# Transformer layer with latent attention, state-space scan and gated feed-forward network

A Trainium2 kernel in Tile, and a series of changes to it. Each change is traced through the code, then its result is given.

The kernel runs one layer on 1024 tokens: an attention branch, a state-space branch and a gated convolution branch, the output projection with its norms, and a gated feed-forward network. Float32 operands are split into a high and a low `F32R` part, mostly by `act.copy` and a subtraction, and `mm3`, `product` and `tok` sum three matmuls per product in PSUM. Attention walks the list of `(h, g)` steps, with `scores` writing masked scores and row maxima and `AF.Exp` writing weights and row sums. The down projection walks `steps`, seven block products P1 to P7 over eleven row pairs in two chunks, with P4 of the second chunk after the loop; each iteration runs the sums listed in `before`, then `prepare_to` splits operands, mostly `LEAD` steps ahead, then the matmuls run. Tile inserts the waits and hands out the slots, and in this last part the engines named in `tc.manual_schedule` keep the order of the code.

## The inputs

The reference program's inputs, by name, type and shape:

~~~text
x: float32 [1, 1024, 1024]
positions: int32 [1, 1024]
norm_mix_pre: float32 [1, 1024]
norm_mix_post: float32 [1, 1024]
norm_ffn_pre: float32 [1, 1024]
norm_ffn_post: float32 [1, 1024]
w_in: float32 [1, 1024, 2212]
mla_q_norm: float32 [1, 256]
mla_w_q_up: float32 [1, 256, 768]
mla_kv_norm: float32 [1, 128]
mla_w_kv_up: float32 [1, 128, 1024]
sc_conv_w: float32 [1, 3, 256]
ssd_conv_w: float32 [1, 4, 768]
ssd_conv_b: float32 [1, 768]
ssd_dt_bias: float32 [1, 4]
ssd_a_log: float32 [1, 4]
ssd_d: float32 [1, 4]
ssd_norm: float32 [1, 256]
w_out: float32 [1, 1024, 1024]
ffn_w_up: float32 [1, 1024, 5632]
ffn_conv_w: float32 [1, 3, 5632]
ffn_conv_b: float32 [1, 5632]
ffn_w_down: float32 [1, 2816, 1024]
~~~

## The kernel

This version passes the check below. Parts that the changes do not touch are left out, as marked.

~~~python
import math
from contextlib import ExitStack
import concourse.bass as bass
import concourse.tile as tile
from concourse import mybir
from concourse._compat import with_exitstack
F32 = mybir.dt.float32
F32R = mybir.dt.float32r
BF16 = mybir.dt.bfloat16
I32 = mybir.dt.int32
AF = mybir.ActivationFunctionType
ALU = mybir.AluOpType
PSUM = bass.MemoryType.PSUM
DRAM = bass.MemoryType.DRAM
D = 1024
T = 1024
H = 8
NOPE = 64
ROPE = 32
QK = NOPE + ROPE
VD = 64
FFN = 2816
EPS = 1e-6
SCALE = QK ** -0.5
NEG = -1e30
KD = D // 128
NT = T // 128
NJ = FFN // 128
NQ = 420
_COLS = {}
# ... lines 31 to 35 left out
NCP = _n
@with_exitstack
def trunk(ctx: ExitStack, tc: tile.TileContext, x, xt, pos, cp, cst, amask, gains, wqkv, win, wqn, wqr, wkn,
# ... lines 39 to 41 left out
    def newpool(stack, name, bufs=1, **kw):
        if kw.get("space") is not DRAM:
            kw.setdefault("reuse_waits", "tile")
        return stack.enter_context(tc.tile_pool(name=name, bufs=bufs, **kw))
# ... lines 46 to 49 left out
    cpt = const.tile([128, NCP], F32, name="cpt")
    ct = const.tile([128, 384], F32, name="ct")
    post = const.tile([128, NT], I32, name="post")
# ... lines 53 to 56 left out
    ones = const.tile([128, 2], F32, name="ones")
    dve.memset(ones, 1.0)
    def par(name, i=0, w=1):
        c = _COLS[name] + i
        return cpt[:, c:c + w]
    def load_raw(src, w=1024):
        if more and more[2] % 3 == 2:
            raw = more[0].tile([128, 1024], F32, name="xraw")
        else:
            raw = wst.tile([128, 1024], F32, name="raw", bufs=2)
        if more:
            more[2] += 1
        sp.dma_start(out=raw[:, 0:w], in_=src)
        return raw
    more = []
    def split_w(raw, w=1024, eng=None):
        if more and more[1] % 4 == 3:
            hi = more[0].tile([128, 1024], F32R, name="xhi")
            lo = more[0].tile([128, 1024], F32R, name="xlo")
        else:
            hi = wst.tile([128, 1024], F32R, name="whi", bufs=3)
            lo = wst.tile([128, 1024], F32R, name="wlo", bufs=3)
        if more:
            more[1] += 1
        act.copy(hi[:, 0:w], raw[:, 0:w])
        (eng or pool).tensor_tensor(out=lo[:, 0:w], in0=raw[:, 0:w], in1=hi[:, 0:w].bitcast(F32), op=ALU.subtract)
        return hi, lo
    def load_w(src, w=1024):
        return split_w(load_raw(src, w), w)
    def mm3(ps, ah, al, bh, bl, start, stop):
        pe.matmul(ps, ah, bh, start=start, stop=False)
        pe.matmul(ps, ah, bl, start=False, stop=False)
        return pe.matmul(ps, al, bh, start=False, stop=stop)
    def rsqrt(sp_, v, n, tag, bufs=2):
        y = sp_.tile([128, n], F32, name=tag + "_y", bufs=bufs)
        t = sp_.tile([128, n], F32, name=tag + "_t", bufs=bufs)
# ... lines 93 to 102 left out
    def rsqrt_act(sp_, v, n, tag, bufs=2):
        y = sp_.tile([128, n], F32, name=tag + "_y", bufs=bufs)
        t = sp_.tile([128, n], F32, name=tag + "_t", bufs=bufs)
        act.activation(t, v, AF.Sqrt)
        dve.reciprocal(out=y, in_=t)
        dve.tensor_tensor(out=t, in0=y, in1=y, op=ALU.mult)
        dve.scalar_tensor_tensor(out=t, in0=t, scalar=-0.5, in1=v, op0=ALU.mult, op1=ALU.mult)
        dve.scalar_tensor_tensor(out=y, in0=t, scalar=1.5, in1=y, op0=ALU.add, op1=ALU.mult)
        return y
# ... lines 112 to 115 left out
    for i in range(4, 8):
        y[i] = yA.tile([128, T], F32, name=f"y{i}")
    acts = ExitStack()
    keep = newpool(acts, "keep")
    qkvT = [keep.tile([128, 2, T], F32R, name="a8", bufs=3) for _ in range(3)]
# ... lines 121 to 123 left out
    def bank(tag="sk"):
        return psA.tile([128, 512], F32, name=tag)
    ah = newpool(a, "ah", side="right")
    hh = ah.tile([128, KD, T], F32R, name="hh")
    hl = ah.tile([128, KD, T], F32R, name="hl")
    al = newpool(a, "al")
    rB = al.tile([128, T], F32, name="rB")
    cq_ss = al.tile([128, 2 * NT], F32, name="cq_ss")
    x_ss = al.tile([128, NT], F32, name="x_ss")
    crs = ExitStack()
    crp = newpool(crs, "crp")
    craw = crp.tile([128, NT, NQ], F32, name="craw")
    rope_d = dram.tile([32, T], F32, name="rope_d")
    krope_d = dram.tile([32, 2, T], F32, name="krope_d")
    qrope_d = dram.tile([2, 128, 2, T], F32, name="qrope_d")
    def mean_square(t):
        xk = st1.tile([128, D], F32, name="xk", bufs=4)
        junk = st1.tile([128, D], BF16, name="junk", bufs=1)
        sp.dma_start(out=xk, in_=x[t * 128:(t + 1) * 128, :])
        act.activation(junk, xk, AF.Square, accum_out=x_ss[:, t:t + 1])
    def angles():
        pf = al.tile([128, NT], F32, name="pf")
        dve.tensor_copy(pf, post)
        ang = al.tile([128, NT, 16], F32, name="ang")
# ... lines 148 to 150 left out
        nn = al.tile([128, NT, 16], F32, name="nn")
# ... lines 152 to 160 left out
        sc = al.tile([128, NT, 32], F32, name="sc")
        hs = al.tile([128, NT, 16], F32, name="hs")
# ... lines 163 to 167 left out
    with ExitStack() as g0:
# ... lines 169 to 171 left out
        zero = st.tile([128, 420], F32R, name="zero", bufs=1)
# ... lines 173 to 175 left out
        for k in range(KD):
            wr = st.tile([128, NQ], F32, name="wr", bufs=2)
            wh = st.tile([128, NQ], F32R, name="wh", bufs=2)
            wl = st.tile([128, NQ], F32R, name="wl", bufs=2)
            xr = st.tile([128, T], F32, name="xr", bufs=2)
# ... lines 181 to 208 left out
    if True:
        ms = small.tile([128, NT], F32, name="ms")
        dve.tensor_scalar(out=ms, in0=x_ss, scalar1=1.0 / D, scalar2=EPS, op0=ALU.mult, op1=ALU.add)
        rx = rsqrt(small, ms, NT, "rs")
    def col_to_rows(col, n, stack_pool, dst, tag):
        pt = bank()
        pe.transpose(pt[0:n, 0:128], col, ident)
        sb = stack_pool.tile([n, 128], F32, name="c_sb")
        dr = dram.tile([n, 128], F32, name=tag + "_dr")
        dve.tensor_copy(sb, pt[0:n, 0:128])
        sp.dma_start(out=dr, in_=sb)
        sp.dma_start(out=dst, in_=dr.rearrange("a b -> (a b)").partition_broadcast(dst.shape[0]))
    col_to_rows(rx, NT, small, rB, "rx")
    with ExitStack() as g2:
        st = newpool(g2, "st2")
        tb = st.tile([32, T], F32, name="tb")
# ... lines 225 to 230 left out
        jk = st.tile([128, 256], BF16, name="jk")
# ... lines 232 to 235 left out
        v2 = st.tile([128, 2, NT], F32, name="v2")
        r2 = st.tile([128, NT], F32, name="r2")
# ... lines 238 to 264 left out
        kr = st.tile([128, NT, 32], F32, name="kr")
        ko = st.tile([128, NT, 32], F32, name="ko")
        kt = st.tile([128, NT, 16], F32, name="kt")
# ... lines 268 to 274 left out
        ks = st.tile([32, 2, T], F32R, name="ks")
# ... lines 276 to 283 left out
        dtv = al.tile([128, NT, 4], F32, name="dtv")
# ... lines 285 to 289 left out
    xbc = [xp.tile([128, 2, T], F32, name=f"xbc{i}") for i in range(3)]
    marks = []
    def in_tile(src, after=None):
# ... lines 293 to 300 left out
        u = ut.tile([128, T], F32, name="u")
# ... lines 302 to 305 left out
    def taps(dst, u, wname, i, width):
        for s in range(1, width):
            dve.scalar_tensor_tensor(out=dst[:, s:T], in0=u[:, 0:T - s], scalar=par(wname, i * width + width - 1 - s),
                                     in1=dst[:, s:T], op0=ALU.mult, op1=ALU.add)
    dve.tensor_tensor(out=dtv, in0=dtv, in1=par("dtb", 0, 4).unsqueeze(1).broadcast_to([128, NT, 4]), op=ALU.add)
    dtf = dtv.rearrange("p c h -> p (c h)")
    e = al.tile([128, 32], F32, name="e")
    s_ = al.tile([128, 32], F32, name="s_")
    s2 = al.tile([128, 32], F32, name="s2")
    po = al.tile([128, 32], F32, name="po")
# ... lines 316 to 327 left out
    av = al.tile([128, 4], F32, name="av")
    act.activation(av, par("alog", 0, 4), AF.Exp)
    adt = al.tile([128, NT, 4], F32, name="adt")
# ... lines 331 to 335 left out
    acs = al.tile([128, 32], F32, name="acs")
# ... lines 337 to 339 left out
    acr = al.tile([32, 128], F32, name="acr")
    dve.tensor_copy(acr, pa2[0:32, 0:128])
    acs_d = dram.tile([NT, 4, 128], F32, name="acs_d")
    sp.dma_start(out=acs_d.rearrange("c h l -> (c h) l"), in_=acr)
    for i in range(6):
        u = in_tile(win[i], last_sq if i == 2 else None)
        if i == 1:
            tc.add_manual_dep(first_tr.ins, marks[2].ins.name,
                              mybir.DependencyInfo(mybir.DependencyClass.NoSync, mybir.DependencyReason.DATA),
                              reason="the norms of c_q and c_kv take that long")
        acc = ut.tile([128, T], F32, name="acc", bufs=1)
# ... lines 351 to 356 left out
    with ExitStack() as g4:
        st = newpool(g4, "st4")
        tb = [st.tile([128, T], F32, name=f"tb{i}") for i in range(2)]
# ... lines 360 to 366 left out
        for hf in range(2):
# ... lines 368 to 373 left out
            for j in range(2):
                t1 = st.tile([128, 512], F32, name="t1", bufs=2)
                t2 = st.tile([128, 512], F32, name="t2", bufs=1)
                qr = st.tile([128, 2, 512], F32R, name="qr", bufs=2)
# ... lines 378 to 388 left out
    vs = sd.tile([128, NT], F32, name="vs")
    for c in range(NT):
        cs = slice(c * 128, (c + 1) * 128)
        aB = sd.tile([128, 4, 128], F32, name="aB", bufs=2)
        sp.dma_start(out=aB, in_=acs_d[c].rearrange("h l -> (h l)").partition_broadcast(128))
        eB = sd.tile([128, 4, 128], F32, name="eB")
        act.activation(eB, aB, AF.Exp)
        dg = sd.tile([128, 4, 128], F32, name="dg", bufs=2)
# ... lines 397 to 405 left out
        xd = sd.tile([128, 4, 64], F32, name="xd", bufs=2)
        dve.tensor_tensor(out=xd, in0=px[:, 0:256].rearrange("p (h q) -> p h q", h=4),
                          in1=dtv[:, c, :].unsqueeze(2).broadcast_to([128, 4, 64]), op=ALU.mult)
        if c < NT - 1:
            bt = sd.tile([128, 256], F32, name="bt")
            act.copy(bt, px[:, 256:512])
            xe = sd.tile([128, 4, 64], F32, name="xe")
# ... lines 413 to 416 left out
        M = dg
# ... lines 418 to 421 left out
        if c > 0:
            Cd = sd.tile([128, 4, 128], F32, name="Cd")
# ... lines 424 to 432 left out
        if c < NT - 1:
# ... lines 434 to 437 left out
            new = sd.tile([128, 4, 64], F32, name="prev", bufs=2)
# ... lines 439 to 449 left out
        sq = sd.tile([128, 2, 128], F32, name="sq")
# ... lines 451 to 456 left out
    col_to_rows(rs, NT, small, rB2 := sd.tile([128, T], F32, name="rB2"), "r2")
# ... lines 458 to 461 left out
    for i in range(2):
# ... lines 463 to 465 left out
        acc = ut.tile([128, T], F32, name="acc", bufs=1)
        act.activation(acc, uc, AF.Copy, scale=par("scw", i * 3 + 2))
        taps(acc, uc, "scw", i, 3)
        ub = in_tile(win[10 + 3 * i])
# ... lines 470 to 472 left out
    for i in range(4):
        y[i] = yB.tile([128, T], F32, name=f"y{i}")
    b = ExitStack()
    psb = newpool(b, "psb", bufs=2, space=PSUM)
    def sbank(tag):
        return psb.tile([128, 512], F32, name=tag, bufs={"po": 1, "pt": 3, "S": 4}[tag])
    vp = newpool(b, "vp")
    bk = newpool(b, "bk")
    Kt = [bk.tile([QK + 32 * i, 2, T], F32R, name=f"K{i}") for i in range(2)]
    Qt = [bk.tile([QK + 32 * i, 2, T], F32R, name=f"Q{i}") for i in range(2)]
# ... lines 483 to 485 left out
    mstrip = bk.tile([128, T], F32, name="mstrip")
    sp.dma_start(out=mstrip, in_=amask)
    for i in range(2):
        sp.dma_start(out=Kt[i][rope0[i]:rope0[i] + ROPE].bitcast(F32), in_=krope_d)
    pdz = [[bk.tile([128, 512], F32R, name=f"pd{i}{j}") for j in range(2)] for i in range(2)]
    for i in range(2):
        for j in range(2):
            pool.memset(pdz[i][j][:, 0:128].bitcast(F32), 0.0)
    lsum = bk.tile([128, H, NT], F32, name="lsum")
    wvb = [bk.tile([128, 512], F32R, name=f"wv{i}") for i in range(2)]
# ... lines 496 to 498 left out
    def values(q, V, g):
        t = 2 * g
        pv = sbank("pt")
        for u in range(2):
            ts = slice((t + u) * 128, (t + u + 1) * 128)
            ds = slice(q * 256, (q + 1) * 256)
            mm3(pv[:, u * 256:(u + 1) * 256], kvT[:, 0, ts], kvT[:, 1, ts], wvb[0][:, ds], wvb[1][:, ds], True,
                True)
        pvv = pv.rearrange("p (u h d) -> p u h d", u=2, h=4)
        act.copy(V[:, t:t + 2, :, 0:64], pvv)
        dve.tensor_tensor(out=V[:, t:t + 2, :, 64:128], in0=pvv, in1=V[:, t:t + 2, :, 0:64].bitcast(F32),
                          op=ALU.subtract)
# ... lines 511 to 516 left out
    def first_rows(K, hf, src):
        ts = slice(hf * 512, (hf + 1) * 512)
        act.copy(K[0:64, 0, ts], src[0:64, :])
        return dve.tensor_tensor(out=K[0:64, 1, ts], in0=src[0:64, :], in1=K[0:64, 0, ts].bitcast(F32),
                                 op=ALU.subtract)
    def project(pr):
        cs = slice(pr * 128, (pr + 1) * 128)
        kst = wk_.tile([128, T], F32, name="kst")
        qst = wk_.tile([128, T], F32, name="qst")
        rest = []
        for hf in range(2):
            ts = slice(hf * 512, (hf + 1) * 512)
            pk = sbank("S")
            mm3(pk, wkh[:, cs], wkl[:, cs], kvT[:, 0, ts], kvT[:, 1, ts], True, True)
            if pr:
                act.copy(kst[:, ts], pk)
# ... lines 533 to 549 left out
    def prepare(h):
# ... lines 551 to 553 left out
        K, Q = Kt[eo], Qt[eo]
# ... lines 555 to 559 left out
        for j in range(2):
            r0 = rope0[eo] + 16 * j
            sp.dma_start(out=Q[r0:r0 + 16].bitcast(F32), in_=qrope_d[j, 16 * h:16 * (h + 1)])
        return last
    def a8(own):
        return own.tile([128, 4, 512], F32R, name="a8", bufs=3 if own is keep else 11)
    ysp = {}
    def split_y(tp, kh, own):
        ts = slice(tp * 256, (tp + 1) * 256)
        w_ = ysp[tp, kh] = a8(own)
        for k in range(4):
            act.copy(w_[:, k, 0:256], y[4 * kh + k][:, ts])
            dve.tensor_tensor(out=w_[:, k, 256:512], in0=y[4 * kh + k][:, ts], in1=w_[:, k, 0:256].bitcast(F32),
                              op=ALU.subtract)
    def scores(h, g):
        K, Q = Kt[h % 2], Qt[h % 2]
        P = []
        wide = g > 1
        m = wk_.tile([128, 2 + 2 * wide], F32, name=f"m{wide}", bufs=4)
        for jj in range(2):
            j = 2 * g + jj
            n = (j + 1) * 128
            qs = slice(j * 128, (j + 1) * 128)
            p = wk_.tile([128, T], F32, name="P", bufs=7)
            first = n if n <= 512 else min(512, n - 256)
            for c, (c0, e_) in enumerate(((0, first), (first, n - first))[:1 + wide]):
                S = sbank("S")
                w = max(256, e_)
                last_score[0] = mm3(S[:, 0:w], Q[:, 0, qs], Q[:, 1, qs], K[:, 0, c0:c0 + w], K[:, 1, c0:c0 + w], True, True)
                dve.tensor_tensor_reduce(out=p[:, c0:c0 + e_], in0=S[:, 0:e_],
                                         in1=mstrip[:, T - n + c0:T - n + c0 + e_], scale=1.0, scalar=-3e38,
                                         op0=ALU.add, op1=ALU.max, accum_out=m[:, 2 * c + jj:2 * c + jj + 1])
            P.append(p)
        if wide:
            dve.tensor_tensor(out=m[:, 0:2], in0=m[:, 0:2], in1=m[:, 2:4], op=ALU.max)
        m = m[:, 0:2]
        dve.tensor_scalar(out=m, in0=m, scalar1=-SCALE, scalar2=None, op0=ALU.mult)
        for jj in range(2):
            j = 2 * g + jj
            n = (j + 1) * 128
            last_exp[0] = act.activation(P[jj][:, 0:n], P[jj][:, 0:n], AF.Exp, scale=SCALE, bias=m[:, jj:jj + 1],
                                         accum_out=lsum[:, h, j:j + 1])
        return P
    def transposed(P, g, kk):
        pt = sbank("pt")
        if kk == g:
            pth, ptl = pdz[cnt[0] % 2]
            cnt[0] += 1
            pe.transpose(pt[:, 128:256], P[1][:, (2 * g + 1) * 128:(2 * g + 2) * 128], ident)
            for jj in range(2):
                pe.transpose(pt[:, 256 + jj * 128:384 + jj * 128], P[jj][:, 2 * g * 128:(2 * g + 1) * 128], ident)
            sl = slice(128, 512)
            parts = ((2 * g, 256), (2 * g + 1, 0))
        else:
            pth = wk_.tile([128, 512], F32R, name="pth", bufs=2)
            ptl = wk_.tile([128, 512], F32R, name="ptl", bufs=2)
            for kz in range(2):
                for jj in range(2):
                    kb = 2 * kk + kz
                    pe.transpose(pt[:, kz * 256 + jj * 128:kz * 256 + (jj + 1) * 128],
                                 P[jj][:, kb * 128:(kb + 1) * 128], ident)
            sl = slice(0, 512)
            parts = ((2 * kk, 0), (2 * kk + 1, 256))
        act.copy(pth[:, sl], pt[:, sl])
        dve.tensor_tensor(out=ptl[:, sl], in0=pt[:, sl], in1=pth[:, sl].bitcast(F32), op=ALU.subtract)
        return pth, ptl, parts
    def weighted(h, g, kk, V, pth, ptl, parts):
# ... lines 627 to 629 left out
        o = po[0][:, (g % 2) * 256:(g % 2 + 1) * 256]
        for z, (kb, c0) in enumerate(parts):
            pe.matmul(o, V[:, kb, h % 4, :], pth[:, c0:c0 + 256], start=kk == 0 and z == 0, stop=False)
            pe.matmul(o, V[:, kb, h % 4, :], ptl[:, c0:c0 + 256], start=False, stop=kk == g and z == 1)
        if last and kk == g:
            pr, eo = divmod(h, 2)
            G = g // 2
            tmp = wk_.tile([64, 512], F32, name="tmp")
# ... lines 638 to 642 left out
    def normalise(pr):
        if pr == 3:
            raw = [load_raw(wout[k]) for k in (4, 5)]
            with tc.issue_after(prepared.ins):
                for k in (4, 5):
                    wk[k] = split_w(raw[k - 4])
            split_y(0, 1, keep)
            split_y(2, 1, keep)
        li = wk_.tile([128, 2 * NT], F32, name="li")
        dve.reciprocal(out=li, in_=lsum[:, 2 * pr:2 * pr + 2, :].rearrange("p a b -> p (a b)"))
        pt = sbank("pt")
        pe.transpose(pt[0:16, 0:128], li, ident)
        lr = wk_.tile([16, 128], F32, name="lr")
        dve.tensor_copy(lr, pt[0:16, 0:128])
        ld = dram.tile([2, T], F32, name="ld", bufs=2)
        rows_out[0] = sp.dma_start(out=ld.rearrange("a (j q) -> (a j) q", q=128), in_=lr)
        lB = wk_.tile([128, T], F32, name="lB")
        for eo in range(2):
            spread[0] = sp.dma_start(out=lB[eo * 64:(eo + 1) * 64, :], in_=ld[eo].partition_broadcast(64))
        dve.tensor_tensor(out=y[pr], in0=y[pr], in1=lB, op=ALU.mult)
    cnt = [0]
    rows_out = [None]
    po, last_exp, spread, last_score = [None], [None], [None], [None]
    wk = {}
    queue = []
    def drain(n):
        while len(queue) > n:
            weighted(*queue.pop(0))
    prepared = prepare(0)
    orders = (0, 1, 2, 3), (3, 2, 1, 0)
    steps = [(h, g) for h in range(H) for g in orders[h == H - 1]]
    ahead = [scores(*steps[i]) for i in range(1)]
    for i, (h, g) in enumerate(steps):
        if i % 4 == 0:
            if h % 4 == 0:
                drain(0)
                V = vp.tile([128, NT, 4, 128], F32R, name="V")
                for g_ in range(3):
                    values(h // 4, V, g_)
                with tc.issue_after(last_score[0].ins):
                    for g_ in range(3, 4):
                        values(h // 4, V, g_)
            if h + 1 < H:
                prepared = prepare(h + 1)
        if i + 1 < len(steps):
            ahead.append(scores(*steps[i + 1]))
        P = ahead.pop(0)
        for kk in range(g + 1):
# ... lines 691 to 698 left out
    def cbank():
        return psc.tile([128, 512], F32, name="cb", bufs=6)
    x2_d = dram.tile([T, D], F32, name="x2_d")
    cw = ExitStack()
    split_y(1, 1, ac)
    split_y(3, 1, ac)
    with tc.issue_after(rows_out[0].ins), tc.issue_after(last_exp[0].ins):
        wk[6] = load_w(wout[6])
    with tc.issue_after(spread[0].ins):
        wk[7] = load_w(wout[7])
    for tp in (0, 2, 1, 3):
# ... lines 710 to 715 left out
    gpost = cgp.tile([128, D], F32, name="gpost")
    sp.dma_start(out=gpost, in_=gains[0].partition_broadcast(128))
    cwk = newpool(cw, "cwk")
    gpre = cwk.tile([128, D], F32, name="gpre")
    sp.dma_start(out=gpre, in_=gains[1].partition_broadcast(128))
    ops = {"11": [a8(ac), a8(ac)], "21": [a8(ac), a8(ac)]}
    hrow = [None] * NT
    H0, H1 = slice(0, 512), slice(512, 1024)
    def put(nm, src, t):
        if nm not in ops:
            own = {"T2": (keep, keep), "22": (keep, ac)}.get(nm, (ac, ac))
            ops[nm] = [a8(o_) for o_ in own]
        ts = slice((t % 4) * 128, (t % 4 + 1) * 128)
        pt = psc.tile([128, 512], F32, name="tp", bufs=2)
        for q in range(4):
            pe.transpose(pt[:, q * 128:(q + 1) * 128], src[:, q * 128:(q + 1) * 128], ident)
        hA, hB = ops[nm]
        ptv = pt.rearrange("p (k t) -> p k t", k=4)
        act.copy(hA[:, :, ts], ptv)
        dve.tensor_tensor(out=hB[:, :, ts], in0=ptv, in1=hA[:, :, ts].bitcast(F32), op=ALU.subtract)
    def sum_put(nm, t, eng, late=False):
# ... lines 737 to 746 left out
        else:
            dst = cwk.tile([128, 512], F32, name="t4", bufs=2) if t < 6 else h0[:, H1]
# ... lines 749 to 754 left out
    def out_weights(g):
        r = {k: wk[k] for k in korder[g][:3 if g else 4]}
        for k in korder[g][len(r):]:
            r[k] = split_w(load_raw(wout[k]), eng=dve if k % 2 or not g else pool)
        wk.clear()
        wk.update(r)
        return r
    def out_products(g, grp, ws):
        po = [[cbank(), cbank()] for _ in grp]
        for ki, k in enumerate(korder[g]):
            wh, wl = ws[k]
            for i, t in enumerate(grp):
                w_ = ysp[t // 2, k // 4][:, k % 4, :]
                c0 = (t % 2) * 128
                for dh in range(2):
                    ds = slice(dh * 512, (dh + 1) * 512)
                    mm3(po[i][dh], w_[:, c0:c0 + 128], w_[:, 256 + c0:384 + c0], wh[:, ds], wl[:, ds], ki == 0, ki == 7)
        return po
    def load_x(grp):
        r = []
        for t in grp:
            for dh in range(2):
                xk = cxk.tile([128, 512], F32, name="xk", bufs=5)
                act.dma_start(out=xk, in_=x[t * 128:(t + 1) * 128, dh * 512:(dh + 1) * 512])
                r.append(xk)
        return r
    def norms(grp, po, xks):
        jk = cwk.tile([128, 512], BF16, name="jk2")
        n = len(grp)
        def mean(ss):
            v = cwk.tile([128, 3], F32, name="v1", bufs=2)
            dve.tensor_tensor(out=v[:, 0:n], in0=ss[:, 0:n, 0], in1=ss[:, 0:n, 1], op=ALU.add)
            dve.tensor_scalar(out=v[:, 0:n], in0=v[:, 0:n], scalar1=1.0 / D, scalar2=EPS, op0=ALU.mult, op1=ALU.add)
            return rsqrt_act(cwk, v[:, 0:n], n, f"rn{n}")
        ss1 = cwk.tile([128, 3, 2], F32, name="ss1", bufs=2)
        ss2 = cwk.tile([128, 3, 2], F32, name="ss2", bufs=2)
        for i, t in enumerate(grp):
            if t in (0, 4, 6, 7):
                m = cwk.tile([128, D], F32, name="mxa", bufs=2)
            elif t in (1, 5):
                m = cmr.tile([128, D], F32, name="mxb", bufs=2)
            else:
                m = cwk.tile([128, D], F32, name="mxc", bufs=2)
# ... lines 798 to 842 left out
    g_d = dram.tile([NJ, 128, T], F32, name="g_d")
    NE = 3
    fr = ExitStack()
    def half(w, c):
        return [v_[:, c].rearrange("p (k c) -> p k c", k=4) for v_ in w]
    def first_weights(j, rg):
        ta = split_w(rg)
        return {"11": half(ta, H0), "12": half(ta, H1)}
# ... lines 851 to 856 left out
    def sab_weights(w, rg, ru, eng):
        sab = fa.tile([128, 1024], F32, name="sab")
        eng.tensor_tensor(out=sab[:, H0], in0=ru[:, H0], in1=ru[:, H1], op=ALU.add)
        eng.tensor_tensor(out=sab[:, H1], in0=sab[:, H0], in1=rg[:, H0], op=ALU.subtract)
        tb = split_w(sab, eng=dve if w is wts[2] else pool)
        w.update({"S1": half(tb, H0), "S2": half(tb, H1)})
        return sab
    def scd_weights(w, rg, ru, sab=None):
        scd = fb.tile([128, 1024], F32, name="scd")
# ... lines 866 to 872 left out
        dh_ = ft.tile([128, 512], F32R, name="a22h", bufs=2)
        dl_ = ft.tile([128, 512], F32R, name="a22l", bufs=2)
# ... lines 875 to 877 left out
    def product(ps, a_, b_, w, start, c=slice(0, 512)):
        wh, wl = w[a_]
        hA, hB = ops[b_]
        for k in range(4):
            for i, (l_, r_) in enumerate(((wh, hA), (wh, hB), (wl, hA))):
                pe.matmul(ps[:, c], l_[:, k, :], r_[:, k, c], start=start and k == 0 and i == 0,
                          stop=k == 3 and i == 2, skip_group_check=not start or c.stop - c.start < 512)
    def conv(dst, i, u):
        act.activation(dst, u, AF.Identity, scale=par("fcw", i * 3 + 2), bias=par("fcb", i))
        taps(dst, u, "fcw", i, 3)
    def pair_first(j, w, early):
        ug = fu.tile([128, T], F32, name="ug", bufs=3)
        b_ = cbank()
        product(b_, "11", "11", w, True)
        act.copy(ug[:, H0], b_)
        if not early:
            return ug, b_
        a_ = cbank()
        product(a_, "12", "21", w, True)
        dve.tensor_tensor(out=ug[:, H0], in0=a_, in1=ug[:, H0], op=ALU.add)
        return ug, b_
    def pair_s1(j, w, ug, b_, early):
        if j < NJ - 1:
            uu = ft.tile([128, T], F32, name="uu", bufs=3)
        else:
            uu = fu.tile([128, T], F32, name="ug", bufs=3)
        c_ = cbank()
        product(c_, "S1", "T1", w, True)
        act.copy(uu[:, H1], c_)
        if not early:
            pair_p2(w, ug)
        return c_, uu
    def pair_p2(w, ug):
        a_ = psc.tile([128, 512], F32, name="tp", bufs=2)
        product(a_, "12", "21", w, True)
        dve.tensor_tensor(out=ug[:, H0], in0=a_, in1=ug[:, H0], op=ALU.add)
    def pair_s2(j, w, ug, b_):
        product(b_, "S2", "T2", w, False)
        act.copy(ug[:, H1], b_)
    def pair_s3(w, b_, uu):
        product(b_, "S3", "T3", w, False)
        dve.tensor_tensor(out=uu[:, H1], in0=b_, in1=uu[:, H1], op=ALU.add)
    def pair_s4(j, w, ug, b_, c_, uu, s3=True):
        product(c_, "S4", "22", w, False)
        dve.tensor_tensor(out=ug[:, H1], in0=c_, in1=ug[:, H1], op=ALU.add)
        if s3:
            pair_s3(w, b_, uu)
    def pair_end(j, w, ug, b_, c_, uu):
        product(b_, "22", "T4", w, False)
        if j == NJ - 1:
            return
        act.copy(uu[:, H0], b_)
        gate(j, ug, uu, ft.tile([128, T], F32, name="cg"), ft.tile([128, T], F32, name="cu"))
    def gate(j, ug, uu, cg, cu):
        conv(cg, j, ug)
        act.activation(cg, cg, AF.Silu)
        conv(cu, NJ + j, uu)
        if j < NJ - 2:
            dve.tensor_tensor(out=uu, in0=cg, in1=cu, op=ALU.mult)
            sp.dma_start(out=g_d[j], in_=uu)
        else:
            dve.tensor_tensor(out=ug, in0=cg, in1=cu, op=ALU.mult)
            late_g.append((j, ug))
    late_g = []
    def raws(j):
        return load_raw(wup[j]), load_raw(wup[NJ + j])
    fst = [pair_first(j, wts[j], True) for j in range(NE)]
    for j in range(NE):
        sab_weights(wts[j], *raws(j), pool if j < 2 else dve)
# ... lines 947 to 967 left out
    for j in range(NE):
        uu = ft.tile([128, T], F32, name="uu", bufs=3)
# ... lines 970 to 976 left out
    def weights(j):
        rg, ru = raws(j)
        w = first_weights(j, rg)
        scd_weights(w, rg, ru, sab_weights(w, rg, ru, dve))
        return w
    for j in range(NE - 1, NJ):
        if j >= NE:
            pair_s2(j, wts[j], *fst[j])
        if j < NJ - 1:
            wts.append(weights(j + 1))
        if j == NJ - 1:
            cu_.append(pair_s1(j, wts[j], *fst[j], True))
            pair_s3(wts[j], fst[j][1], cu_[j][1])
        if j >= NE:
            pair_s4(j, wts[j], *fst[j], *cu_[j], j < NJ - 1)
        if j < NJ - 1:
            fst.append(pair_first(j + 1, wts[j + 1], j == NJ - 2))
        if j < NJ - 2:
            cu_.append(pair_s1(j + 1, wts[j + 1], *fst[j + 1], False))
        pair_end(j, wts[j], *fst[j], *cu_[j])
    last = (NJ - 1, fst[-1][0], cu_[-1][1])
    cgs = [fa.tile([128, T], F32, name="sab"), fb.tile([128, T], F32, name="scd")]
    b_last = fst[-1][1]
    fs.close()
    by_hand = ExitStack()
    by_hand.enter_context(tc.manual_schedule(engines={pe.engine, act.engine, dve.engine, sp.engine}))
    SUB, ADD = ALU.subtract, ALU.add
    def low(eng, lo, src, hi):
        eng.tensor_tensor(out=lo, in0=src, in1=hi.bitcast(F32), op=ALU.subtract)
    def ew(eng, dst, a_, b_, op):
        eng.tensor_tensor(out=dst, in0=a_, in1=b_, op=op)
    acts.close()
    more.clear()
    ds_ = ExitStack()
    xp = {3: newpool(ds_, "x3p", bufs=6)}
    dka = newpool(ds_, "dka", bufs=2)
    for i in (2, 1, 4):
        xp[i] = newpool(ds_, f"x{i}p", bufs=6)
    ab = newpool(ds_, "ab")
    dkb = newpool(ds_, "dkb")
    acc = [ab.tile([128, D], F32, name=f"acc{t}") for t in range(NT)]
    X = {}
    def load_x(i, p_):
        x_ = X[i, p_] = xp[i].tile([128, 1024], F32, name=f"x{i}")
        r_, c_ = 2 * p_ + (i in (2, 4)), H1 if i > 2 else H0
        sp.dma_start(out=x_[:, H0], in_=g_d[r_][:, c_])
        return sp.dma_start(out=x_[:, H1], in_=wdn[r_][:, H0 if i < 3 else H1])
    def store_late():
        j, g = late_g.pop(0)
        return sp.dma_start(out=g_d[j], in_=g)
    nsplit = 0
    def slot(extra=None):
        nonlocal nsplit
        if extra is not None:
            return [xp[extra].tile([128, 1024], F32, name=f"x{extra}").bitcast(F32R) for _ in range(2)]
        i = nsplit % 6
        nsplit += 1
        if i < 3:
            return wst.tile([128, 1024], F32R, name="whi", bufs=3), wst.tile([128, 1024], F32R, name="wlo", bufs=3)
        pl = dka if i < 5 else dkb
        return pl.tile([128, 1024], F32R, name="oh"), pl.tile([128, 1024], F32R, name="ol")
    def split(src, extra=None):
        o = slot(extra)
        act.copy(o[0], src)
        low(dve, o[1], src, o[0])
        return o
    O = {}
    def load_next(i, p_):
        if p_ in chunks[0]:
            load_x(i, p_ + n0)
            if p_ == chunks[0][-1] and p_ + 1 + n0 in chunks[1]:
                load_x(i, p_ + 1 + n0)
    def s1t1(p_):
        y_ = X["s", p_] = wst.tile([128, 1024], F32, name="raw", bufs=2)
        ew(dve, y_[:, H0], X[3, p_][:, H0], X[4, p_][:, H0], ADD)
        ew(dve, y_[:, H1], X[3, p_][:, H1], X[1, p_][:, H1], SUB)
    def s3t3(p_):
        ew(dve, X[3, p_][:, H0], X[1, p_][:, H0], X[3, p_][:, H0], SUB)
        ew(dve, X[3, p_][:, H1], X[4, p_][:, H1], X[3, p_][:, H1], SUB)
    def s2t2(p_):
        ew(dve, X[1, p_][:, H0], X[4, p_][:, H0], X[3, p_][:, H0], SUB)
        ew(dve, X[1, p_][:, H1], X[1, p_][:, H1], X[3, p_][:, H1], ADD)
    def s4t4(p_):
        ew(dve, X[2, p_], X[2, p_], X[1, p_], SUB)
        load_next(1, p_)
    SRC = {"P2": ((2, 0), (2, 0)), "P1": ((1, 0), (1, 0)), "P5": (("s", 1), ("s", 1)), "P6": ((1, 1), (1, 1)),
           "P7": ((3, 1), (3, 1)), "P3": ((2, 1), (4, 0)), "P4": ((4, 0), (2, 1))}
    SUMS = {"P5": s1t1, "P7": s3t3, "P6": s2t2, "P3": s4t4}
    def tok(ps, t, ol, or_, start, stop, more_):
        ts = slice(t * 128, (t + 1) * 128)
        for i, (l_, r_) in enumerate(((ol[0], or_[0]), (ol[0], or_[1]), (ol[1], or_[0]))):
            pe.matmul(ps[t], l_[:, ts], r_[:, H1], start=start and i == 0, stop=stop and i == 2,
                      skip_group_check=more_)
    chunks = (range(0, 5), range(5, 11))
    steps = []
    for ch in chunks:
        steps += [("c", "P2", p_) for p_ in ch]
        for p_ in ch:
            steps += [("b", "P1", p_), ("c", "P5", p_)]
        steps += [("b", q_, p_) for q_ in ("P6", "P7") for p_ in ch]
        if ch is chunks[-1]:
            steps += [("c", "P3", p_) for p_ in ch]
        else:
            for p_ in ch:
                steps += [("c", "P3", p_), ("b", "P4", p_)]
    at = {(q_, p_): k for k, (_, q_, p_) in enumerate(steps)}
    n0 = len(chunks[0])
    units = []
    for k, (_, q_, p_) in enumerate(steps):
        for s_ in SRC[q_]:
            u_ = s_ + (p_,)
            if u_ not in [v[0] for v in units]:
                units.append((u_, k))
    LEAD = 4
    before = {}
    def do(k, f, *a_):
        before.setdefault(max(k, 0), []).append((f, a_))
    for ci, ch in enumerate(chunks):
        k0 = at["P2", ch[0]]
        n = len(ch)
        for i, p_ in enumerate(ch):
            do(at["P1", p_] - LEAD + (-1 if ci else 1), s1t1, p_)
            do(k0 + n - LEAD + 2 + 13 * i // 5, s3t3, p_)
            do(k0 + n - LEAD + 2 + 13 * i // 5, s2t2, p_)
            do(at["P7", ch[0]] + (i - 5 if ci else 2 * i - 1), s4t4, p_)
    for p_ in chunks[0]:
        load_x(2, p_)
    for p_ in chunks[0]:
        for i in (1, 3, 4):
            load_x(i, p_)
        if late_g:
            store_late()
    nu = 0
    fin = None
    xk = {}
    def prepare_to(k):
        nonlocal nu
        while nu < len(units) and units[nu][1] <= k + (LEAD if units[nu][1] < at["P3", chunks[-1][0]] else 7):
            (i, v, p_), k_ = units[nu]
            extra = None
            if k_ >= at["P3", chunks[-1][0]]:
                m = nu - (len(units) - 12)
                extra = 1 if m < 3 else 3 if m < 6 else None
            O[i, v, p_] = split(X[i, p_], extra)
            nu += 1
            if (i, v) in ((2, 1), (3, 1), (4, 0)):
                load_next(i, p_)
    def gather(ps, t, row, c, copy):
        dst = acc[row + t][:, c]
        if copy:
            act.copy(dst, ps[t])
        else:
            ew(dve, dst, ps[t], dst, ADD)
    def squares(t, c):
        jk = fin.tile([128, 512], BF16, name="fjk")
        act.activation(jk, acc[t][:, c], AF.Square, accum_out=ssd_[:, t, c is H1:(c is H1) + 1])
    def gained(t, c):
        ew(dve, acc[t][:, c], acc[t][:, c], gfin[:, c], ALU.mult)
    def load_x2(t):
        xk[t] = fin.tile([128, D], F32, name="fx", bufs=3)
        sp.dma_start(out=xk[t], in_=x2_d[t * 128:(t + 1) * 128, :])
    def scales(t, n=1):
        v = fin.tile([128, 4], F32, name="fv", bufs=2)[:, 0:n]
        ew(dve, v, ssd_[:, t:t + n, 0], ssd_[:, t:t + n, 1], ADD)
        dve.tensor_scalar(out=v, in0=v, scalar1=1.0 / D, scalar2=EPS, op0=ALU.mult, op1=ALU.add)
        return rsqrt_act(fin, v, n, f"fr{n}")
    def finish(t, r, cs):
        for c in cs:
            dve.scalar_tensor_tensor(out=acc[t][:, c], in0=acc[t][:, c], scalar=r, in1=xk[t][:, c], op0=ALU.mult,
                                     op1=ALU.add)
            (act if c is H0 else sp).dma_start(out=out[t * 128:(t + 1) * 128, c], in_=acc[t][:, c])
    prepare_to(-2)
    act.copy(last[2][:, H0], b_last)
    cpool.close()
    psb_ = newpool(ds_, "psb", bufs=4, space=PSUM)
    psc_ = newpool(ds_, "psc", bufs=4, space=PSUM)
    bank = {}
    for k, (bk_, q_, p_) in enumerate(steps):
        ci = p_ >= n0
        ch = chunks[ci]
        for f, a_ in before.get(k, ()):
            f(*a_)
        prepare_to(k)
        first = (p_ == ch[0]) and q_ in ("P2", "P1", "P5")
        if first:
            pool_ = psb_ if bk_ == "b" else psc_
            bank[bk_] = [pool_.tile([128, 512], F32, name="p" + bk_) for _ in range(4)]
        ps = bank[bk_]
        stop = p_ == ch[-1]
        (i, v), (i2, v2) = SRC[q_]
        for t in range(4):
            tok(ps, t, O[i, v, p_], O[i2, v2, p_], first, stop, q_ not in ("P2", "P1", "P5"))
        if stop:
            for row, c in {"P2": ((0, H0),), "P1": ((0, H0),), "P6": ((0, H1),), "P5": ((4, H1),), "P7": ((4, H1),),
                           "P3": ((0, H1),), "P4": ((4, H0),)}[q_]:
                for t in range(4):
                    gather(ps, t, row, c, not ci and q_ in ("P2", "P6", "P5", "P4"))
        if not ci and q_ == "P7" and p_ == ch[0]:
            gate(*last, *cgs)
            store_late()
            fr.close()
            fin = newpool(ds_, "fin")
            gfin = fin.tile([128, D], F32, name="gfin")
            sp.dma_start(out=gfin, in_=gains[2].partition_broadcast(128))
            ssd_ = fin.tile([128, NT, 2], F32, name="ssd")
        if ci:
            n = len(ch)
            if q_ == "P6" and p_ == ch[0]:
                for t in range(4):
                    squares(t, H0)
            if q_ == "P6" and p_ in ch[1:5]:
                gained(p_ - ch[1], H0)
            if q_ == "P3" and p_ == ch[0]:
                for t in range(4):
                    squares(4 + t, H1)
                for t in range(3):
                    load_x2(t)
            if q_ == "P3" and p_ in ch[1:5]:
                gained(4 + p_ - ch[1], H1)
    ps = bank["b"]
    for t in range(4):
        squares(t, H1)
    ch = chunks[-1]
    for t in range(4):
        for p_ in ch:
            tok(ps, t, O[4, 0, p_], O[2, 1, p_], False, p_ == ch[-1], True)
        if t == 0:
            r = scales(0, 4)
# ... lines 1205 to 1216 left out
        if t < 2:
            load_x2(6 + t)
    by_hand.close()
    ds_.close()
_INS = ("x", "xt", "pos", "cp", "cst", "amask", "gains", "wqkv", "win", "wqn", "wqr", "wkn", "wv", "wout",
        "wup", "wdn")
def _layout(i):
    import numpy as np
    f = np.float32
    L = {}
# ... lines 1227 to 1230 left out
    cp = np.zeros((128, NCP), f)
    def put(name, arr, at=0):
        c = _COLS[name] + at
        cp[:, c:c + arr.shape[1]] = arr
    def cols(v):
        return np.asarray(v).reshape(-1, 128).T
# ... lines 1237 to 1258 left out
    def ctile(m):
        k = m.shape[0] // 128
        return m.reshape(k, 128, m.shape[1]).transpose(1, 0, 2).reshape(128, k * m.shape[1])
# ... lines 1262 to 1273 left out
    wu = np.asarray(i["ffn_w_up"])[0]
    L["wup"] = wu.reshape(KD, 128, 2 * NJ, 128).transpose(2, 1, 0, 3).reshape(2 * NJ, 128, 1024)
    L["wdn"] = np.asarray(i["ffn_w_down"])[0].reshape(NJ, 128, D)
    return {k: np.ascontiguousarray(L[k]) for k in _INS}
def kernel(**inputs):
    import concourse.bacc as _bacc
    from concourse.bass_utils import run_bass_kernel_spmd as _run
    arrays = _layout(inputs)
    nc = _bacc.Bacc("TRN2", target_bir_lowering=False, num_devices=1)
    args = [nc.dram_tensor("in_" + k, v.shape, mybir.dt.from_np(v.dtype), kind="ExternalInput").ap()
            for k, v in arrays.items()]
    o = nc.dram_tensor("out_0", (T, D), F32, kind="ExternalOutput").ap()
    with tile.TileContext(nc) as tc:
        trunk(tc, *args, o)
    r = _run(nc, [{"in_" + k: v for k, v in arrays.items()}], core_ids=[0])
    return r.results[0]["out_0"].reshape(1, T, D)
~~~

## The check

Each version is built for the chip and then run in the instruction-level simulator with its race detector on. The run must end, and the outputs must be finite and agree with the reference within bounds. A version can fail by a data race (a PSUM bank conflict among them), a semaphore race, a deadlock, NaN or inf, wrong values, a read of memory that it has not written, or a refusal by the build. The simulator fills memory that was never written with NaN and refuses most reads of bytes that still belong to an earlier tile. Tile gives a tile its slot at its first write; tiles of one tag take their slots in the order in which the code first writes them, while other ready work may be reordered; a deadlock over slots is found when the kernel is built.

## Change 1, to the kernel above

~~~diff
--- before.py
+++ after.py
@@ -999,7 +999,7 @@
     b_last = fst[-1][1]
     fs.close()
     by_hand = ExitStack()
-    by_hand.enter_context(tc.manual_schedule(engines={pe.engine, act.engine, dve.engine, sp.engine}))
+    by_hand.enter_context(tc.manual_schedule(engines={pe.engine, act.engine, dve.engine}))
     SUB, ADD = ALU.subtract, ALU.add
     def low(eng, lo, src, hi):
         eng.tensor_tensor(out=lo, in0=src, in1=hi.bitcast(F32), op=ALU.subtract)
@@ -1008,10 +1008,8 @@
     acts.close()
     more.clear()
     ds_ = ExitStack()
-    xp = {3: newpool(ds_, "x3p", bufs=6)}
     dka = newpool(ds_, "dka", bufs=2)
-    for i in (2, 1, 4):
-        xp[i] = newpool(ds_, f"x{i}p", bufs=6)
+    xp = {i: newpool(ds_, f"x{i}p", bufs=6) for i in (3, 4, 2, 1)}
     ab = newpool(ds_, "ab")
     dkb = newpool(ds_, "dkb")
     acc = [ab.tile([128, D], F32, name=f"acc{t}") for t in range(NT)]
@@ -1021,9 +1019,10 @@
         r_, c_ = 2 * p_ + (i in (2, 4)), H1 if i > 2 else H0
         sp.dma_start(out=x_[:, H0], in_=g_d[r_][:, c_])
         return sp.dma_start(out=x_[:, H1], in_=wdn[r_][:, H0 if i < 3 else H1])
-    def store_late():
+    def store_late(ld_):
         j, g = late_g.pop(0)
-        return sp.dma_start(out=g_d[j], in_=g)
+        with tc.issue_after(ld_.ins):
+            sp.dma_start(out=g_d[j], in_=g)
     nsplit = 0
     def slot(extra=None):
         nonlocal nsplit
@@ -1070,14 +1069,17 @@
     chunks = (range(0, 5), range(5, 11))
     steps = []
     for ch in chunks:
-        steps += [("c", "P2", p_) for p_ in ch]
-        for p_ in ch:
-            steps += [("b", "P1", p_), ("c", "P5", p_)]
-        steps += [("b", q_, p_) for q_ in ("P6", "P7") for p_ in ch]
+        ps_ = list(ch)
+        a0, z0 = ps_[0], ps_[-1]
+        steps += [("c", "P2", p_) for p_ in ps_] + [("b", "P1", p_) for p_ in ps_]
+        for p_ in ps_:
+            two = [("c", "P5", p_), ("b", "P6", p_)]
+            steps += two[::-1] if p_ == z0 else two
+        steps += [("b", "P7", p_) for p_ in ps_]
         if ch is chunks[-1]:
-            steps += [("c", "P3", p_) for p_ in ch]
+            steps += [("c", "P3", p_) for p_ in ps_]
         else:
-            for p_ in ch:
+            for p_ in ps_:
                 steps += [("c", "P3", p_), ("b", "P4", p_)]
     at = {(q_, p_): k for k, (_, q_, p_) in enumerate(steps)}
     n0 = len(chunks[0])
@@ -1095,17 +1097,20 @@
         k0 = at["P2", ch[0]]
         n = len(ch)
         for i, p_ in enumerate(ch):
-            do(at["P1", p_] - LEAD + (-1 if ci else 1), s1t1, p_)
-            do(k0 + n - LEAD + 2 + 13 * i // 5, s3t3, p_)
-            do(k0 + n - LEAD + 2 + 13 * i // 5, s2t2, p_)
+            lead = k0 + 3 * i + (2 if ci == 0 else -4)
+            do(lead, s1t1, p_)
+            do(lead + 1, s3t3, p_)
+            do(max(lead + 2, at["P1", p_] - 3), s2t2, p_)
             do(at["P7", ch[0]] + (i - 5 if ci else 2 * i - 1), s4t4, p_)
-    for p_ in chunks[0]:
-        load_x(2, p_)
-    for p_ in chunks[0]:
-        for i in (1, 3, 4):
-            load_x(i, p_)
-        if late_g:
-            store_late()
+    LEAD = 4
+    if True:
+        for i in (2, 1):
+            for p_ in chunks[0]:
+                ld_ = load_x(i, p_)
+        store_late(ld_)
+        for p_ in chunks[0]:
+            load_x(3, p_)
+            load_x(4, p_)
     nu = 0
     fin = None
     xk = {}
@@ -1173,7 +1178,7 @@
                     gather(ps, t, row, c, not ci and q_ in ("P2", "P6", "P5", "P4"))
         if not ci and q_ == "P7" and p_ == ch[0]:
             gate(*last, *cgs)
-            store_late()
+            ld_ = sp.dma_start(out=g_d[NJ - 1], in_=late_g.pop(0)[1])
             fr.close()
             fin = newpool(ds_, "fin")
             gfin = fin.tile([128, D], F32, name="gfin")
~~~

The change takes `sp` out of the manual schedule, reorders the `x{i}p` pools and first loads, moves P6 beside P5 in `steps`, and re-times `s1t1`, `s3t3` and `s2t2`. Two things are to be checked: whether each `raw` buffer that `s1t1` fills is split before a later `s1t1` needs its slot, and whether every `s2t2` precedes the P6 split of its `X[1, p_]`.

`s1t1` fills a `raw` tile of `wst` (`bufs=2`) on `dve`. The tile is free again after `low(dve, o[1], src, o[0])` in its split, which `prepare_to` issues four iterations before the P5 step. In chunk 0 the P5 steps are 10, 12, 14, 16 and 19, so the splits fall in iterations 6, 8, 10, 12 and 15; `lead` is 2, 5, 8, 11 and 14, and two slots suffice.

In chunk 1, `k0` is 35, so `lead` starts 31, 34, 37, while P5 starts at step 47 and the first split comes in iteration 43. The `s1t1` for pair 7, in iteration 37, needs a slot while pairs 5 and 6 hold both. `dve` keeps code order, so the `low` that would free pair 5 stands behind the waiting `ew`: the circle is closed.

Chunk 0 splits `X[1, p_]` for P6 in iterations 7, 9, 11, 13, 14, and `s2t2` runs in 4, 7, 10, 13, 16. Pair 4 is split before its `s2t2`, a wrong operand. The slot circle is met first, since it already stops the build.

Verdict: it deadlocks.

Result: the version deadlocked.

~~~text
DeadlockException: Deadlock detected!
Tile fx_9776 (needed by I-9777, InstDMACopy from kernel.py::1142) is waiting for a slot of tag 'fx' (without tag= or offset=, a tile's tag is its name) of pool 'fin' (bufs=3); all of that tag's slots are held by fx_9661, fx_9663, fx_9665.
Tile raw_9083 (needed by I-9084, InstTensorTensor from kernel.py::1007) is waiting for a slot of tag 'raw' (without tag= or offset=, a tile's tag is its name) of pool 'wst' (bufs=2); all of that tag's slots are held by raw_8965, raw_9022.
Tile oh_9208 (needed by I-9210, InstTensorCopy from kernel.py::1039) is waiting for a slot of tag 'oh' (without tag= or offset=, a tile's tag is its name) of pool 'dkb' (bufs=1); all of that tag's slots are held by oh_9086.
[cut]
~~~

## Change 2, to the kernel above

~~~diff
--- before.py
+++ after.py
@@ -999,7 +999,7 @@
     b_last = fst[-1][1]
     fs.close()
     by_hand = ExitStack()
-    by_hand.enter_context(tc.manual_schedule(engines={pe.engine, act.engine, dve.engine, sp.engine}))
+    by_hand.enter_context(tc.manual_schedule(engines={pe.engine, act.engine, dve.engine}))
     SUB, ADD = ALU.subtract, ALU.add
     def low(eng, lo, src, hi):
         eng.tensor_tensor(out=lo, in0=src, in1=hi.bitcast(F32), op=ALU.subtract)
@@ -1008,10 +1008,8 @@
     acts.close()
     more.clear()
     ds_ = ExitStack()
-    xp = {3: newpool(ds_, "x3p", bufs=6)}
     dka = newpool(ds_, "dka", bufs=2)
-    for i in (2, 1, 4):
-        xp[i] = newpool(ds_, f"x{i}p", bufs=6)
+    xp = {i: newpool(ds_, f"x{i}p", bufs=6) for i in (3, 4, 2, 1)}
     ab = newpool(ds_, "ab")
     dkb = newpool(ds_, "dkb")
     acc = [ab.tile([128, D], F32, name=f"acc{t}") for t in range(NT)]
@@ -1021,9 +1019,10 @@
         r_, c_ = 2 * p_ + (i in (2, 4)), H1 if i > 2 else H0
         sp.dma_start(out=x_[:, H0], in_=g_d[r_][:, c_])
         return sp.dma_start(out=x_[:, H1], in_=wdn[r_][:, H0 if i < 3 else H1])
-    def store_late():
+    def store_late(ld_):
         j, g = late_g.pop(0)
-        return sp.dma_start(out=g_d[j], in_=g)
+        with tc.issue_after(ld_.ins):
+            sp.dma_start(out=g_d[j], in_=g)
     nsplit = 0
     def slot(extra=None):
         nonlocal nsplit
@@ -1095,17 +1094,18 @@
         k0 = at["P2", ch[0]]
         n = len(ch)
         for i, p_ in enumerate(ch):
-            do(at["P1", p_] - LEAD + (-1 if ci else 1), s1t1, p_)
+            do(at["P1", p_] - LEAD - 1, s1t1, p_)
             do(k0 + n - LEAD + 2 + 13 * i // 5, s3t3, p_)
             do(k0 + n - LEAD + 2 + 13 * i // 5, s2t2, p_)
             do(at["P7", ch[0]] + (i - 5 if ci else 2 * i - 1), s4t4, p_)
-    for p_ in chunks[0]:
-        load_x(2, p_)
-    for p_ in chunks[0]:
-        for i in (1, 3, 4):
-            load_x(i, p_)
-        if late_g:
-            store_late()
+    if True:
+        for i in (2, 1):
+            for p_ in chunks[0]:
+                ld_ = load_x(i, p_)
+        store_late(ld_)
+        for p_ in chunks[0]:
+            load_x(3, p_)
+            load_x(4, p_)
     nu = 0
     fin = None
     xk = {}
@@ -1173,7 +1173,7 @@
                     gather(ps, t, row, c, not ci and q_ in ("P2", "P6", "P5", "P4"))
         if not ci and q_ == "P7" and p_ == ch[0]:
             gate(*last, *cgs)
-            store_late()
+            ld_ = sp.dma_start(out=g_d[NJ - 1], in_=late_g.pop(0)[1])
             fr.close()
             fin = newpool(ds_, "fin")
             gfin = fin.tile([128, D], F32, name="gfin")
~~~

The change takes `sp` out of the manual schedule, reorders the `x{i}p` pools and first loads, places `store_late` behind a named load, and issues the first chunk's `s1t1` two steps earlier. Two things are to be checked: whether each earlier `s1t1` finds a `raw` slot whose readers are already issued, and whether the loads and the `g_d` stores stay correctly ordered without a manual `sp` order.

In chunk 0, P1 stands at steps 5, 7, 9, 11, 13 and P5 one step after each. `at["P1", p_] - LEAD - 1` puts `s1t1` in iterations 0, 2, 4, 6, 8, and `prepare_to` splits the P5 operands in 2, 4, 6, 8, 10. The third `s1t1`, in 4, reuses the slot whose readers were issued in 2, and each later one likewise follows the split two pairs back. Chunk 1 has 36, 38, 40 against splits in 38, 40, 42. `s3t3` and `s2t2` start in 3, 5, 8, 10, 13, so `s1t1` still reads unmodified sources.

`g_d` is a tile, so Tile makes a load wait for an earlier store of its row. Only pair 10 reads rows 20 and 21. Row 20 is stored among the first loads; its readers come in iterations 20 and 27. Row 21 is stored at the end of iteration 20; its readers come in 29.

Each `x` tag takes five first loads in six slots, and every `load_next` follows the last read of the slot it needs. The `issue_after` edge points at a load of pair 4, which does not depend on that store.

Verdict: it passes the check.

Result: the version passed the check.

## Change 3, to the kernel above

~~~diff
--- before.py
+++ after.py
@@ -597,7 +597,7 @@
         for jj in range(2):
             j = 2 * g + jj
             n = (j + 1) * 128
-            last_exp[0] = act.activation(P[jj][:, 0:n], P[jj][:, 0:n], AF.Exp, scale=SCALE, bias=m[:, jj:jj + 1],
+            last_exp[0] = act.activation(P[jj][:, 0:n], P[jj][:, 0:n], AF.Exp, scale=-1.0, bias=m[:, jj:jj + 1],
                                          accum_out=lsum[:, h, j:j + 1])
         return P
     def transposed(P, g, kk):
~~~

The change replaces the multiplier `SCALE` with `-1.0` in the `AF.Exp` activation of `scores`, leaving its bias `m` and its input `P` as they were. Two things are to be checked: whether `-1.0` times the contents of `P` plus `m` equals the scaled score less its row maximum, and whether masked entries come out as zero so that `lsum` stays finite.

`tensor_tensor_reduce` runs with `scale=1.0`, so `P` holds the raw score s plus `mstrip`, and `m` first holds the row maximum. `dve.tensor_scalar(out=m, in0=m, scalar1=-SCALE, ...)` turns it into -SCALE·max, with SCALE = 96^-0.5, about 0.102. The Trainium skill's ScalarE page gives an activation as func(scale·in + bias). The argument is now -s - SCALE·max, where SCALE·s - SCALE·max was needed: the order of the scores is reversed, and the exponent is no longer bounded by zero.

The mask value is `NEG = -1e30`. In the first call, `h` = 0, `g` = 0, `jj` = 0, `n` is 128, and the slice of `mstrip` covers the diagonal block, where every row but the last has masked columns. There `P` is about -1e30, so multiplying by `-1.0` gives about +1e30, and a finite `m` does not change that. Exp of it overflows fp32 to +inf, where a positive multiplier would have given zero. The infinite entries are written back into `P`, and `accum_out` carries them into `lsum`.

Verdict: it produces NaN or inf.

Result: the version produced NaN or inf.

~~~text
NonfiniteError: dt.float32@P_2176_set:[[1024, 128], [1, 128]]_acted has 10918 nonfinite elements, 66.63818359375%
~~~

## Change 4, on top of change 2

~~~diff
--- before.py
+++ after.py
@@ -1069,14 +1069,17 @@
     chunks = (range(0, 5), range(5, 11))
     steps = []
     for ch in chunks:
-        steps += [("c", "P2", p_) for p_ in ch]
-        for p_ in ch:
-            steps += [("b", "P1", p_), ("c", "P5", p_)]
-        steps += [("b", q_, p_) for q_ in ("P6", "P7") for p_ in ch]
+        ps_ = list(ch)
+        a0, z0 = ps_[0], ps_[-1]
+        steps += [("c", "P2", p_) for p_ in ps_] + [("b", "P1", p_) for p_ in ps_]
+        for p_ in ps_:
+            two = [("c", "P5", p_), ("b", "P6", p_)]
+            steps += two[::-1] if p_ == z0 else two
+        steps += [("b", "P7", p_) for p_ in ps_]
         if ch is chunks[-1]:
-            steps += [("c", "P3", p_) for p_ in ch]
+            steps += [("c", "P3", p_) for p_ in ps_]
         else:
-            for p_ in ch:
+            for p_ in ps_:
                 steps += [("c", "P3", p_), ("b", "P4", p_)]
     at = {(q_, p_): k for k, (_, q_, p_) in enumerate(steps)}
     n0 = len(chunks[0])
~~~

The change reorders `steps` so that all P1 steps follow P2 and P6 alternates with P5, while the formulas that place the operand sums stay the same. Two things are to be checked: whether each `s2t2` falls between the P1 and P6 splits of its `X[1, p_]`, and whether each `raw` buffer from `s1t1` is split before a later `s1t1` needs its slot.

`steps` now has P1 of chunk 0 at 5 to 9, P5 at 10, 12, 14, 16, 19 and P6 at 11, 13, 15, 17, 18. `prepare_to` splits these operands four iterations ahead, so `X[1, p_]` is split for P1 in 1 to 5 and for P6 in 7, 9, 11, 13, 14. `s2t2` runs in 3, 5, 8, 10, 13, between the two for each pair. In chunk 1 it runs in 39, 41, 44, 46, 49, 52, after the P1 splits of 37 to 42 and before the P6 splits of 44, 46, 48, 50, 52, 53.

`at["P1", p_] - LEAD - 1` now puts `s1t1` in consecutive iterations 0, 1, 2, 3, 4. The P5 splits that read the `raw` tiles fall in 6, 8, 10, 12, 15. The tag has `bufs=2`: pairs 0 and 1 take both slots in iterations 0 and 1.

In iteration 2 the first `ew` of pair 2's `s1t1` waits for a slot. Pair 0's slot is freed only after its `low` on `dve` in iteration 6. `dve` keeps code order, so that `low` is behind the waiting `ew`, and neither can be issued.

Verdict: it deadlocks.

Result: the version deadlocked.

~~~text
DeadlockException: Deadlock detected!
Tile raw_8349 (needed by I-8350, InstTensorTensor from kernel.py::1007) is waiting for a slot of tag 'raw' (without tag= or offset=, a tile's tag is its name) of pool 'wst' (bufs=2); all of that tag's slots are held by raw_8303, raw_8330.
Tile x3_8641 (needed by I-8642, InstDMACopy from kernel.py::1020) is waiting for a slot of tag 'x3' (without tag= or offset=, a tile's tag is its name) of pool 'x3p' (bufs=6); all of that tag's slots are held by x3_8253, x3_8259, x3_8265, x3_8271, x3_8277, x3_8622.
Tile x1_8747 (needed by I-8748, InstDMACopy from kernel.py::1020) is waiting for a slot of tag 'x1' (without tag= or offset=, a tile's tag is its name) of pool 'x1p' (bufs=6); all of that tag's slots are held by x1_8237, x1_8240, x1_8243, x1_8246, x1_8249, x1_8680.
[cut]
~~~

## Change 5, to the kernel above

~~~diff
--- before.py
+++ after.py
@@ -587,13 +587,11 @@
                 w = max(256, e_)
                 last_score[0] = mm3(S[:, 0:w], Q[:, 0, qs], Q[:, 1, qs], K[:, 0, c0:c0 + w], K[:, 1, c0:c0 + w], True, True)
                 dve.tensor_tensor_reduce(out=p[:, c0:c0 + e_], in0=S[:, 0:e_],
-                                         in1=mstrip[:, T - n + c0:T - n + c0 + e_], scale=1.0, scalar=-3e38,
-                                         op0=ALU.add, op1=ALU.max, accum_out=m[:, 2 * c + jj:2 * c + jj + 1])
+                                         in1=mstrip[:, T - n + c0:T - n + c0 + e_], scale=-SCALE,
+                                         scalar=m[:, jj:jj + 1] if c else 3e38,
+                                         op0=ALU.add, op1=ALU.min, accum_out=m[:, 2 * c + jj:2 * c + jj + 1])
             P.append(p)
-        if wide:
-            dve.tensor_tensor(out=m[:, 0:2], in0=m[:, 0:2], in1=m[:, 2:4], op=ALU.max)
-        m = m[:, 0:2]
-        dve.tensor_scalar(out=m, in0=m, scalar1=-SCALE, scalar2=None, op0=ALU.mult)
+        m = m[:, 2:4] if wide else m
         for jj in range(2):
             j = 2 * g + jj
             n = (j + 1) * 128
~~~

The change folds `-SCALE` into `tensor_tensor_reduce`, reduces with `min`, seeds the second piece's reduction with the first piece's result, and drops the separate maximum and scaling of `m`. Two things are to be checked: whether the seed `m[:, jj:jj + 1]` makes `m[:, 2:4]` cover the whole row when `wide`, and whether the `AF.Exp` multiplier fits what `p` now holds.

With `wide`, the loop over `c` makes two pieces, for example 384 and 256 columns at `j` = 4. The first reduces into `m[:, jj:jj + 1]` from 3e38; the second starts from that column and reduces with `min` into `m[:, 2 + jj:3 + jj]`. So `m[:, 2:4]` holds the minimum over the whole row. Both pieces carry the factor `-SCALE`, so this minimum is -SCALE times the row maximum, the bias that the exponential needs. Without `wide`, the single piece gives the same in `m`.

`out=p` receives the same scaled values: `p` is now -SCALE·(s + mask). The activation still reads `P[jj]` with `scale=SCALE`, so its argument is -SCALE²·(s + mask) + `m`, with SCALE² = 1/96.

The first call has `n` = 128, the diagonal block, where every row but the last has masked columns. With `NEG = -1e30` a masked entry of `p` is about +1.02e29, and the argument about +1.04e28. Exp overflows fp32 to +inf there, `P` receives the infinities, and `accum_out` sums them into `lsum`. Unmasked entries also have the wrong sign and factor.

Verdict: it produces NaN or inf.

Result: the version produced NaN or inf.

~~~text
NonfiniteError: dt.float32@P_2176_set:[[1024, 128], [1, 128]]_acted has 8128 nonfinite elements, 49.609375%
~~~

## Change 6, on top of change 2

~~~diff
--- before.py
+++ after.py
@@ -1069,14 +1069,17 @@
     chunks = (range(0, 5), range(5, 11))
     steps = []
     for ch in chunks:
-        steps += [("c", "P2", p_) for p_ in ch]
-        for p_ in ch:
-            steps += [("b", "P1", p_), ("c", "P5", p_)]
-        steps += [("b", q_, p_) for q_ in ("P6", "P7") for p_ in ch]
+        ps_ = list(ch)
+        a0, z0 = ps_[0], ps_[-1]
+        steps += [("c", "P2", p_) for p_ in ps_] + [("b", "P1", p_) for p_ in ps_]
+        for p_ in ps_:
+            two = [("c", "P5", p_), ("b", "P6", p_)]
+            steps += two[::-1] if p_ == z0 else two
+        steps += [("b", "P7", p_) for p_ in ps_]
         if ch is chunks[-1]:
-            steps += [("c", "P3", p_) for p_ in ch]
+            steps += [("c", "P3", p_) for p_ in ps_]
         else:
-            for p_ in ch:
+            for p_ in ps_:
                 steps += [("c", "P3", p_), ("b", "P4", p_)]
     at = {(q_, p_): k for k, (_, q_, p_) in enumerate(steps)}
     n0 = len(chunks[0])
@@ -1086,7 +1089,6 @@
             u_ = s_ + (p_,)
             if u_ not in [v[0] for v in units]:
                 units.append((u_, k))
-    LEAD = 4
     before = {}
     def do(k, f, *a_):
         before.setdefault(max(k, 0), []).append((f, a_))
@@ -1094,10 +1096,12 @@
         k0 = at["P2", ch[0]]
         n = len(ch)
         for i, p_ in enumerate(ch):
-            do(at["P1", p_] - LEAD - 1, s1t1, p_)
-            do(k0 + n - LEAD + 2 + 13 * i // 5, s3t3, p_)
-            do(k0 + n - LEAD + 2 + 13 * i // 5, s2t2, p_)
+            lead = k0 + 3 * i + (2 if ci == 0 else -4)
+            do(lead, s1t1, p_)
+            do(lead + 1, s3t3, p_)
+            do(max(lead + 2, at["P1", p_] - 3), s2t2, p_)
             do(at["P7", ch[0]] + (i - 5 if ci else 2 * i - 1), s4t4, p_)
+    LEAD = 4
     if True:
         for i in (2, 1):
             for p_ in chunks[0]:
~~~

The change moves P6 beside P5 in `steps`, puts all P1 steps before them, and places `s1t1`, `s3t3` and `s2t2` by a new `lead` formula. Two things are to be checked: whether `s2t2` has rewritten each `X[1, p_]` before `prepare_to` splits it for P6, and whether `s1t1` never needs a `raw` slot whose split is issued later.

`prepare_to` splits a P5 or P6 operand four iterations before its step; `LEAD` is set before its first call. In chunk 0 the P6 steps are 11, 13, 15, 17, 18, so the splits fall in 7, 9, 11, 13, 14. `max(lead + 2, at["P1", p_] - 3)` gives `s2t2` in 4, 7, 10, 13, 16. Pairs 0 to 3 are in time, since `before` runs ahead of `prepare_to` in one iteration. Pair 4 is split in 14 and rewritten in 16, so P6 would take a wrong operand.

That fault shows only in values; slots are settled while the kernel is built. `raw` has `bufs=2`. In chunk 0 `s1t1` runs in 2, 5, 8, 11, 14 against P5 splits in 6, 8, 10, 12, 15, which fits.

Chunk 1 has `k0` = 35 and an offset of -4, so `s1t1` runs in 31, 34, 37. P5 begins at step 47, and its first splits come in 43 and 45. In 37 pairs 5 and 6 hold both slots and pair 7's `ew` waits on `dve`. The `low` freeing pair 5 comes later on `dve`, which keeps code order, so neither can ever be issued.

Verdict: it deadlocks.

Result: the version deadlocked.

~~~text
DeadlockException: Deadlock detected!
Tile fx_9776 (needed by I-9777, InstDMACopy from kernel.py::1141) is waiting for a slot of tag 'fx' (without tag= or offset=, a tile's tag is its name) of pool 'fin' (bufs=3); all of that tag's slots are held by fx_9661, fx_9663, fx_9665.
Tile raw_9083 (needed by I-9084, InstTensorTensor from kernel.py::1007) is waiting for a slot of tag 'raw' (without tag= or offset=, a tile's tag is its name) of pool 'wst' (bufs=2); all of that tag's slots are held by raw_8965, raw_9022.
Tile oh_9208 (needed by I-9210, InstTensorCopy from kernel.py::1039) is waiting for a slot of tag 'oh' (without tag= or offset=, a tile's tag is its name) of pool 'dkb' (bufs=1); all of that tag's slots are held by oh_9086.
[cut]
~~~
